# A change to a kernel

A Trainium2 kernel in raw Bass. Each change is traced through the code before it is run; then its result is given, and at the end why.

## The inputs

From the reference program:

~~~python
D_MODEL = 1024
BATCH = 1
SEQ = 2048
DEPTH = 1
DEC_BATCH = 8
DEC_SEQ = 4
PAST_LEN = 16384
PAGE_SIZE = 128
N_META = 16
D_MIX = D_MODEL
D_POOL = D_MIX // 2
D_REC = D_MIX - D_POOL
POOL_WINDOWS = (2, 4, 8, 16)
N_POOL_GROUPS = len(POOL_WINDOWS)
POOL_GROUP = D_POOL // N_POOL_GROUPS
POOL_BUF = max(POOL_WINDOWS) - 1
REC_HEAD_F = 128
N_REC_HEADS = D_REC // REC_HEAD_F
REC_HEAD_I = D_REC // N_REC_HEADS
REC_CHUNK = 64
D_FF = 2816
CONV_W = 3
D_IN = D_POOL + 4 * D_REC
EPS = 1e-6
kernel_name = 'hymba_pool_hgrn2_convffn_step'
_drawn_inputs = setup_inputs
def setup_inputs(seed: int = 0) -> dict:
    key = jax.random.key(seed)
    ks = jax.random.split(key, 21)
    nrm = lambda k, shape, s: jax.random.normal(k, shape, jnp.float32) * s
    return {
        'x_prompt': nrm(ks[0], (BATCH, SEQ, D_MODEL), 1.0),
        'x_sample': nrm(ks[1], (DEC_BATCH, DEC_SEQ, D_MODEL), 1.0),
        'state_pool': nrm(ks[2], (DEPTH, DEC_BATCH, POOL_BUF, D_POOL), 1.0),
        'state_rec': nrm(ks[3], (DEPTH, DEC_BATCH, N_REC_HEADS, REC_HEAD_F, REC_HEAD_I), 0.3),
        'state_conv': nrm(ks[4], (DEPTH, DEC_BATCH, CONV_W - 1, D_FF), 1.0),
        'meta_tokens': nrm(ks[5], (N_META, D_MODEL), 1.0),
        'norm1_g': 1.0 + nrm(ks[6], (DEPTH, D_MODEL), 0.02),
        'w_in': nrm(ks[7], (DEPTH, D_MODEL, D_IN), D_MODEL ** -0.5),
        'w_pool': nrm(ks[8], (DEPTH, N_POOL_GROUPS, POOL_GROUP, POOL_GROUP), POOL_GROUP ** -0.5),
        'pool_scale': 1.0 + nrm(ks[9], (DEPTH, D_POOL), 0.02),
        'lb_raw': nrm(ks[10], (DEPTH, D_REC), 0.1),
        'rec_norm_g': 1.0 + nrm(ks[11], (DEPTH, REC_HEAD_I), 0.02),
        'w_out': nrm(ks[12], (DEPTH, D_MIX, D_MODEL), D_MIX ** -0.5),
        'norm2_g': 1.0 + nrm(ks[13], (DEPTH, D_MODEL), 0.02),
        'w_a': nrm(ks[14], (DEPTH, D_MODEL, D_FF), D_MODEL ** -0.5),
        'w_b': nrm(ks[15], (DEPTH, D_MODEL, D_FF), D_MODEL ** -0.5),
        'conv_w': nrm(ks[16], (DEPTH, CONV_W, D_FF), CONV_W ** -0.5),
        'conv_b': nrm(ks[17], (DEPTH, D_FF), 0.01),
        'w_down': nrm(ks[18], (DEPTH, D_FF, D_MODEL), D_FF ** -0.5),
        'final_g': 1.0 + nrm(ks[19], (D_MODEL,), 0.02),
    }
def setup_inputs(seed=0):
    import zlib
    import numpy as np
    out = dict(_drawn_inputs(seed))
    spreads = {}
    factors = {'meta_tokens': 4.452,
     'pool_scale': 5.268,
     'rec_norm_g': 6.982,
     'norm2_g': 2.751,
     'conv_b': 8.0,
     'final_g': 2.843}
    for name, (base, spread) in spreads.items():
        noise = np.random.default_rng([zlib.crc32(name.encode()), seed]).standard_normal(out[name].shape)
        drawn = base * np.exp(spread * noise) if base else spread * noise
        out[name] = __import__('jax').numpy.asarray(drawn.astype(out[name].dtype))
    for name, factor in factors.items():
        out[name] = (out[name] * factor).astype(out[name].dtype)
    return out
~~~

## The kernel

This version passes the check below. Parts that the changes do not touch are left out, as marked.

~~~python
from contextlib import ExitStack, contextmanager
import numpy as np
import concourse.bass as bass
from concourse import mybir
F32 = mybir.dt.float32
F32R = mybir.dt.float32r
ALU = mybir.AluOpType
ACT = mybir.ActivationFunctionType
P = 128
D_MODEL = 1024
SEQ = 2048
DEC_BATCH = 8
# ... lines 13 to 16 left out
HEADS = 4
# ... lines 18 to 24 left out
BLOCK = 512
BLOCKS = SEQ // BLOCK
TILES = BLOCK // P
# ... lines 28 to 35 left out
LEVELS = 7
# ... lines 37 to 52 left out
C_IDENT = 0
C_MASK = C_IDENT + P
C_RESET = C_MASK + (1 + LEVELS) * P
# ... lines 56 to 60 left out
def shape_tables():
# ... lines 62 to 67 left out
    for n in range(LEVELS):
# ... lines 69 to 88 left out
        self.engine, self.sem, self.base, self.n = engine, sem, 0, 0
# ... lines 90 to 102 left out
def trunk_step(nc, x_prompt, x_sample, state_pool, state_rec, state_conv, meta_tokens, vectors, w_in, w_pool,
               w_out, w_a, w_b, w_down, final_g, tables,
               y_prompt, y_sample, pool_prompt, rec_prompt, conv_prompt, pool_sample, rec_sample, conv_sample):
    with ExitStack() as ctx:
# ... lines 107 to 112 left out
        x_tok = sb("x_tok", [P, TILES + 1, D_MODEL])
# ... lines 114 to 140 left out
        ps = ctx.enter_context(nc.psum_tensor("ps", [P, 8, 512], F32))
        ident = tab[:, C_IDENT:C_IDENT + P]
        masks = tab[:, C_MASK:C_MASK + (1 + LEVELS) * P]
# ... lines 144 to 146 left out
        def part(at, *shape):
            n = int(np.prod(shape))
            v = arena[:, at:at + n]
            if len(shape) == 2:
                return v.rearrange("p (a b) -> p a b", a=shape[0])
            if len(shape) == 3:
                return v.rearrange("p (a b c) -> p a b c", a=shape[0], b=shape[1])
            return v
# ... lines 155 to 167 left out
        v_tok = part(9280, TILES + 1, 512)
# ... lines 169 to 173 left out
        m_lv = [part(11840, LEVELS, BLOCK), part(15424, LEVELS, BLOCK)]
        dec = part(19008, 2, BLOCK)
        yg = part(11840, TILES, 512)
        hyg = part(13888, HEADS * HEAD)
        u_sum = part(23902, 2, POOL_BUF + BLOCK)
        a_all = part(20062, (1 + LEVELS) * P)
        a_sum = part(21086, 4 * P)
        a_two = part(21086, 2, 2 * P)
        kd_tok = part(21598, 2, P)
        kd = part(21854, 2, BLOCK)
        qe = part(22878, 2, BLOCK)
        hu_ext = part(15424, SEQS, EXT)
        hu_sum = part(15703, 2, SEQS * EXT)
        pool_rows = part(16261, 512)
        u_rows = part(16773, HEADS * SAMPLES)
        pool_in = part(16901, HEADS * DEC_BATCH * POOL_BUF)
        s0 = [part(19008, DEC_BATCH, P), part(17392, DEC_BATCH, P)]
# ... lines 191 to 235 left out
        dec_ready, dec_exp, kd_ready, eg_ready, qe_ready, lv_ready = (
            sem("dec_ready"), sem("dec_exp"), sem("kd_ready"), sem("eg_ready"), sem("qe_ready"), sem("lv_ready"))
        a_done, a_masked, at_ready, kdt_done, kdt_ready, o_done, su_done, s_ready = (
            sem("a_done"), sem("a_masked"), sem("at_ready"), sem("kdt_done"), sem("kdt_ready"),
            sem("o_done"), sem("su_done"), sem("s_ready"))
# ... lines 241 to 261 left out
        x2_ready, hx2_ready, out_ready, hout_ready = (
            sem("x2_ready"), sem("hx2_ready"), sem("out_ready"), sem("hout_ready"))
        y_stored = [sem(f"y_stored{t}") for t in range(TILES)]
        stored, last_t, last_taken = sem("stored"), sem("last_t"), sem("last_taken")
        block = ctx.enter_context(nc.Block())
        def u_ext(hd):
            return part(20062, POOL_BUF + BLOCK) if hd else x_tok[:, TILES, 0:POOL_BUF + BLOCK]
        def win(w):
            return slice(w * P, (w + 1) * P)
        def main(t):
            return slice(HEAD + P * t, HEAD + P * (t + 1))
        def f_bank(head, hd):
            return 4 + head
        def two_banks(head):
# ... lines 276 to 303 left out
        def exponent(engine, b, h, i):
            g = g_t[:, h, HEAD:WIDE]
            if i == 1:
                if not (isinstance(b, int) and h == 0):
                    engine.wait_ge(kd_ready, 4 * b + h)
            elif not (isinstance(b, int) and h == 0 and i == 0):
                engine.wait_ge(lv_ready, LEVELS * (4 * b + h) + max(i - 1, 0))
            if i == LEVELS:
                gw = g.rearrange("p (w t) -> p w t", t=P)
                engine.tensor_tensor(dec[:, i % 2, :].rearrange("p (w t) -> p w t", t=P),
                                gw[:, :, P - 1:P].broadcast_to([P, TILES, P]), gw, ALU.subtract).then_inc(dec_ready, 1)
            else:
                exponents(engine, dec[:, i % 2, :], g, 2 ** i, BLOCK).then_inc(dec_ready, 1)
        @block.sync
        def _(sp):
            def split(u):
                return w_split[u] if isinstance(u, int) else w_split[bass.ds(u, 1)].rearrange("a p n -> (a p) n")
# ... lines 321 to 323 left out
            def unit(b, slot, u, fours, dst, src, kept=None):
                if not (isinstance(b, int) and isinstance(u, int) and u < 4):
                    sp.wait_ge(unit_done, b * UNITS + u - 3)
                    if isinstance(b, int):
                        sp.wait_ge(split_stored[slot], 16 * fours)
                    elif isinstance(u, int) and u < 4:
                        sp.wait_ge(split_stored[slot], 16 * (UNITS // 4))
                if not isinstance(b, int):
# ... lines 332 to 335 left out
                if isinstance(u, int) and u == 3:
                    keep(0, 0)
                if not isinstance(u, int) or u >= 3:
# ... lines 339 to 346 left out
            def body(b):
                for s in range(4):
                    unit(b, s, U_F + s, U_F // 4, raw(s, KD), w_in_t[:, :, 1024 + s * P:1024 + (s + 1) * P])
                if isinstance(b, int):
# ... lines 351 to 353 left out
                if not isinstance(b, int):
# ... lines 355 to 357 left out
                if not isinstance(b, int):
                    for t in range(TILES):
                        sp.wait_ge(y_stored[t], 16 * b)
                        sp.dma_start(x_tok[:, t, :], x_prompt[bass.ds(b * BLOCK + P * t, P), :]).then_inc(
# ... lines 362 to 366 left out
                for m in range(8):
                    n, i = (m // 4, m % 4) if isinstance(b, int) else (m // 2 % 2, m % 2 + 2 * (m // 4))
# ... lines 369 to 374 left out
                for n in range(2):
                    cols = slice(n * 512, (n + 1) * 512)
                    for j in range(2):
# ... lines 378 to 380 left out
                        if (n, j) == (0, 1 if isinstance(b, int) else 0):
                            if isinstance(b, int):
# ... lines 383 to 394 left out
            def store_y(b):
                for t in range(TILES):
                    sp.wait_ge(out_ready, 4 * b + t + 1)
                    sp.dma_start(y_prompt[bass.ds(b * BLOCK + P * t, P), :], x_tok[:, t, :]).then_inc(y_stored[t], 16)
# ... lines 399 to 405 left out
            for t in range(TILES):
                sp.dma_start(x_tok[:, t, :], x_prompt[P * t:P * (t + 1), :]).then_inc(x_loaded[t], 16)
                if t == 0:
                    sp.dma_start(tab[:, 0:P], tables[:, 0:P]).then_inc(ident_loaded, 16)
                if t == 1:
                    sp.dma_start(x_tok[0:N_META, TILES, :], meta_tokens).then_inc(hx_loaded, 16)
                    sp.dma_start(x_tok[N_META:HEAD, TILES, :], x_sample).then_inc(hx_loaded, 16)
# ... lines 413 to 418 left out
            for h in range(HEADS):
                sp.wait_ge(s_ready, BLOCKS * HEADS * TILES)
# ... lines 421 to 429 left out
        def _(pool):
# ... lines 431 to 445 left out
            def ahead(b):
                for h in (1, 2, 3) if isinstance(b, int) else (2, 3):
                    if h == 1:
                        pool.wait_ge(rec_stored[0], 16 * HEADS // 2)
                    for i in range(1 + LEVELS):
# ... lines 451 to 459 left out
        def _(pe):
# ... lines 461 to 464 left out
            def weights(b, u, s, fours):
                if isinstance(b, int):
# ... lines 467 to 494 left out
            def rows_turned(t, half, to):
                    for k in range(4):
                        last = nc.tensor.transpose(
                            ps[:, to, k * P:(k + 1) * P],
                            xn[:, t % 2, (4 * half + k) * P:(4 * half + k + 1) * P], ident)
                    last.then_inc(xt_done, 1)
            def head_transposes(w):
                pe.wait_ge(hxn_ready, w + 1)
                for k in range(KD):
                    last = nc.tensor.transpose(ps[:, w, k * HEAD:(k + 1) * HEAD], xn[0:HEAD, w, k * P:(k + 1) * P],
                                               ident[0:HEAD, 0:HEAD])
# ... lines 506 to 515 left out
            def feature_tile(b, u, banks):
                weights(b, u, u % 4, u // 4)
                if isinstance(banks, tuple):
# ... lines 519 to 539 left out
            def out_by_token(b):
# ... lines 541 to 555 left out
                pe.wait_ge(s_ready, 16 * b + 16)
# ... lines 557 to 577 left out
            def y_transposes(b, hd):
                for t in range(TILES):
# ... lines 580 to 582 left out
                    for h in range(HEADS):
                        last = nc.tensor.transpose(ps[:, y_bank(t, hd), win(h)], o_tok[:, t, win(h)], ident)
# ... lines 585 to 627 left out
            def attention(b, hd):
                def scores(i):
# ... lines 630 to 632 left out
                    if w == 0:
                        pe.wait_ge(lv_ready, LEVELS * (4 * b + h + 1))
                    if not (isinstance(n, int) and n < 2):
# ... lines 636 to 639 left out
                    for l in range(1 + LEVELS):
                        out = ps[:, 2 * (i % 2) + l // 4, win(l % 4)]
                        if l == 0:
                            last = nc.tensor.matmul(out, k_t[:, h, c], q_t[:, h, c], start=True, stop=True)
                        else:
                            m = m_lv[h % 2][:, l - 1, win(w)]
                            last = nc.tensor.matmul(out, m, m, start=True, stop=True)
                    last.then_inc(a_done, 1)
                def kd_transposed(i):
                    h, w, n = i // TILES, i % TILES, 16 * b + i
                    if w == 0:
                        pe.wait_ge(kd_ready, 4 * b + h + 1)
                        pe.wait_ge(qe_ready, 4 * b + h + 1)
                    if not (isinstance(n, int) and n < 1):
                        pe.wait_ge(kdt_ready, n)
                    if not (isinstance(n, int) and n < 2):
                        pe.wait_ge(s_ready, n - 1)
                    nc.tensor.transpose(ps[:, 5, 0:P], kd[:, h % 2, win(w)], ident).then_inc(kdt_done, 1)
                def outputs(i):
                    h, w, n = i // TILES, i % TILES, 16 * b + i
                    hc = win(h)
                    o = ps[:, 4, 0:P]
                    pe.wait_ge(at_ready, n + 1)
                    if not (isinstance(n, int) and n < 1):
                        pe.wait_ge(o_taken, n)
                    for l in range((1 + LEVELS) // 2 if hd else (1 + LEVELS) // 4):
                        nc.tensor.matmul(o, (a_sum if hd else a_two[:, i % 2, :])[:, win(l)], v_tok[:, w, hc], start=l == 0,
                                         stop=False)
# ... lines 668 to 674 stand in the diff
                if hd:
                    pe.wait_ge(u_rows_ready, 1)
                scores(1)
                pe.wait_ge(v_taken, 4 * b + 4)
                kd_transposed(0)
                for i in range(HEADS * TILES):
                    if i + 1 < HEADS * TILES:
                        kd_transposed(i + 1)
                    outputs(i)
                    ahead = hd and i in GATE_BEHIND[1] and i == TILES - 2
                    if ahead:
                        gate_tile(b, hd, GATE_BEHIND[hd][i])
                    if not hd and i in U_BEHIND:
                        u_tile(b, U_BEHIND[i])
                    if not hd and i in GATE_BEHIND[0]:
                        gate_tile(b, 0, GATE_BEHIND[0][i])
                    if i + 2 < HEADS * TILES:
                        scores(i + 2)
                    if hd and i in GATE_BEHIND[1] and not ahead:
                        gate_tile(b, hd, GATE_BEHIND[hd][i])
                    if i in PRODUCT_BEHIND:
                        pool_product(b, hd, PRODUCT_BEHIND[i])
            def u_tile(b, g):
                if g == 3:
                    pe.wait_ge(u_taken, 4 * b + 2)
                feature_tile(b, U_U + g, u_bank(g))
            def gate_tile(b, hd, g):
                if hd:
                    pe.wait_ge(*((gate_taken, g) if g else (u_taken, 4)))
# ... lines 704 to 722 left out
            def head_attention():
                for h in range(HEADS):
                    hc = win(h)
# ... lines 726 to 738 left out
                    nc.tensor.transpose(ps[0:HEAD, 5, 0:P], h_kd, ident).then_inc(hkdt_done, 1)
# ... lines 740 to 752 left out
                    nc.tensor.matmul(ps[:, 4, N_META:HEAD], v_tok[0:HEAD, TILES, hc], ha_t[0:HEAD, N_META:HEAD],
                                     start=False, stop=True, skip_group_check=True)
                    last = nc.tensor.matmul(ps[:, 4, 0:N_META], v_tok[0:HEAD, TILES, hc], ha_t[0:HEAD, 0:N_META],
# ... lines 756 to 761 left out
                    for n0 in range(0, SEQS, 4):
                        m = min(4, SEQS - n0)
                        last = nc.tensor.matmul(ps[:, 1 + n0 // 4, 0:m * P], kd_tok[0:HEAD, 0, :],
# ... lines 765 to 767 left out
                    nc.tensor.transpose(ps[0:HEAD, 4, 0:P], o_feat, ident).then_inc(ho_done, 1)
            def body(b, hd):
# ... lines 770 to 784 left out
                if hd:
                    pe.wait_ge(small_loaded, 16)
                    pe.wait_ge(pool_state_loaded, 16)
                    for g in range(HEADS):
                        last = nc.tensor.transpose(ps[:, 3, g * 120:(g + 1) * 120],
                                                   pool_rows[0:120, g * P:(g + 1) * P], ident[0:120, 0:120])
# ... lines 791 to 799 left out
                if hd:
                    pe.wait_ge(u_taken, 4)
                    for g in range(HEADS):
                        last = nc.tensor.transpose(ps[0:SAMPLES, 3, g * P:(g + 1) * P],
                                                   u_rows[:, g * SAMPLES:(g + 1) * SAMPLES], ident)
# ... lines 805 to 808 left out
                if hd:
# ... lines 810 to 815 left out
                    pe.wait_ge(s_ready, 16)
                    for h in range(HEADS):
                        last = nc.tensor.transpose(ps[:, 5, h * HEAD:(h + 1) * HEAD],
                                                   o_tok[0:HEAD, TILES, h * P:(h + 1) * P], ident[0:HEAD, 0:HEAD])
                    last.then_inc(hxt_done, 1)
                    first_out()
                    pe.wait_ge(s_ready, 16)
# ... lines 823 to 827 left out
            def up(b, hd):
# ... lines 829 to 851 left out
                def head_first():
# ... lines 853 to 869 left out
                    for f in range(FT):
                        last = nc.tensor.transpose(ps[:, 7, f * 16:(f + 1) * 16], conv_rows[0:16, f * P:(f + 1) * P],
                                                   ident[0:16, 0:16])
# ... lines 873 to 879 left out
                def head_pair(j):
                    for r in range(2):
                        taken = 2 if isinstance(j, int) else 2 * j + r - 1
# ... lines 883 to 899 left out
            def conv_out_half(half):
# ... lines 901 to 905 left out
                for f in range(11 * half, 11 * half + 11):
                    last = nc.tensor.transpose(ps[0:16, CONV_OUT_BANKS[f % 11 // 4], win(f % 11 % 4)], conv_out[:, f, :], ident)
# ... lines 908 to 974 left out
            nc.tensor.transpose(ps[:, 7, 0:V_END], vec_rows[0:V_END, :], ident[0:V_END, 0:V_END]).then_inc(setup_t, 1)
# ... lines 976 to 980 left out
            for g in range(HEADS):
                last = nc.tensor.transpose(ps[0:POOL_BUF, 0, g * P:(g + 1) * P], u_hist[:, g, :], ident)
            last.then_inc(last_t, 1)
            for f in range(FT):
                last = nc.tensor.transpose(ps[0:2, 1 + f // 4, (f % 4) * P:(f % 4 + 1) * P], conv_hist[:, f, :], ident)
            last.then_inc(last_t, 1)
        @block.scalar
        def _(act):
            own = Order(act, act_order)
            def square(x, t, n):
                if not (isinstance(n, int) and n == 0):
                    act.wait_ge(squared, n)
                nc.scalar.activation(junk, x[:, t, :], ACT.Square, accum_out=sumsq[:, t:t + 1]).then_inc(squared, 1)
            def head_square(n):
                act.wait_ge(squared, n)
                nc.scalar.activation(junk[0:HEAD, :], x_tok[0:HEAD, TILES, :], ACT.Square,
# ... lines 997 to 1002 left out
            def rows_hi(n, t, own_buffers=False):
                buf = t32_first[t] if own_buffers else t32
                for half in range(2):
                    act.wait_ge(t32_ready, 2 * (n + t) + half + 1)
                    nc.scalar.copy(h_hi[:, 4 * half:4 * half + 4, main(t)],
                                   buf[:, half, :].rearrange("p (k n) -> p k n", k=4)).then_inc(h_hi_ready, 1)
            def head_hi(w):
                act.wait_ge(ht32_ready, w + 1)
                nc.scalar.copy(h_hi[:, :, 0:HEAD], t32_head.rearrange("p (k n) -> p k n", k=KD)
                               ).then_inc(hh_hi_ready, 1)
            def cast(*units):
                for u in units:
                    act.wait_ge(w_loaded[u % 4], 16 * (u // 4 + 1))
                    nc.scalar.copy(w_hi[:, u % 4, :], w_raw[:, u % 4, 0, :]).then_inc(w_cast, 1)
            def decays(b, h, steps):
                for i in steps:
                    act.wait_ge(dec_ready, 8 * (4 * b + h) + i + 1)
                    nc.scalar.activation(dec[:, i % 2, :], dec[:, i % 2, :], ACT.Exp).then_inc(dec_exp, 1)
                    if i == LEVELS:
                        g = g_t[:, h, HEAD:WIDE]
                        if not (isinstance(b, int) and h == 0):
                            act.wait_ge(s_ready, 16 * b if h < 2 else 16 * b + 4 * (h - 1))
# ... lines 1025 to 1037 left out
            def head_recurrence(take_u):
                take_u(0)
                for h in range(HEADS):
# ... lines 1041 to 1043 left out
                    nc.scalar.copy(kd_tok[0:HEAD, 0, :], ps[0:HEAD, 5, 0:P]).then_inc(hkdt_ready, 1)
# ... lines 1045 to 1051 left out
                    nc.scalar.copy(o_feat, ps[:, 4, 0:HEAD]).then_inc(hof_ready, 1)
                    act.wait_ge(ho_done, h + 1)
                    nc.scalar.copy(o_tok[0:HEAD, TILES, win(h)], ps[0:HEAD, 4, 0:P]).then_inc(ho_taken, 1)
# ... lines 1055 to 1057 left out
                    nc.scalar.activation(o_junk[0:HEAD, :], o_tok[0:HEAD, TILES, win(h)], ACT.Square,
# ... lines 1059 to 1062 left out
            def body(b, hd):
# ... lines 1064 to 1089 left out
                if hd:
# ... lines 1091 to 1094 left out
                    decays(b, 0, range(6, 1 + LEVELS))
                    cast(13)
                else:
                    for h in range(2):
                        decays(b, h, range(1 + LEVELS))
                if hd:
                    act.wait_ge(kd_ready, 1)
                    head_states(0)
                act.wait_ge(unit_done, UNITS * b + U_V + 4)
                if hd:
                    nc.scalar.copy(v_tok[0:HEAD, TILES, :], ps[0:HEAD, v_bank(TILES, 1), :])
                for t in range(TILES):
                    nc.scalar.copy(v_tok[:, t, :], ps[:, v_bank(t, hd), :]).then_inc(v_taken, 1)
                if hd:
                    head_decays(0)
                def take_gate(g):
                    act.wait_ge(unit_done, UNITS * b + U_GATE + g + 1)
                    act.wait_ge(eg_ready, 4 * b + g + 1)
                    if hd:
                        nc.scalar.copy(gate_t[:, g, FRONT], ps[:, 6, 0:CUT])
                        nc.scalar.copy(gate_t[:, g, BACK], ps[:, 7, HEAD:CUT]).then_inc(gate_taken, 1)
                    else:
                        nc.scalar.copy(gate_t[:, g, HEAD:WIDE], ps[:, 6 + g % 2, :]).then_inc(gate_taken, 1)
# ... lines 1118 to 1120 left out
                def take_u(g):
# ... lines 1122 to 1124 left out
                    if hd:
                        he = hu_ext
                        nc.scalar.copy(he[:, 0, POOL_BUF:EXT], ps[:, 6, 0:N_META])
                        nc.scalar.copy(he[:, 1:SEQS, POOL_BUF:POOL_BUF + DEC_SEQ],
                                       ps[:, 6, N_META:HEAD].rearrange("p (n t) -> p n t", t=DEC_SEQ))
                        nc.scalar.copy(u_rows[:, g * SAMPLES:(g + 1) * SAMPLES], ps[:, 6, N_META:HEAD])
                        nc.scalar.copy(u_ext(hd)[:, POOL_BUF:POOL_BUF + BLOCK].rearrange("p (a n) -> p a n", a=2),
                                       ps[:, 6:8, HEAD:CUT]).then_inc(u_taken, 1)
                    else:
                        nc.scalar.copy(u_ext(hd)[:, POOL_BUF:POOL_BUF + BLOCK], ps[:, u_bank(g), :]).then_inc(u_taken, 1)
# ... lines 1135 to 1151 left out
                if hd:
                    take_gate(0)
                    act.wait_ge(u_rows_t, 1)
                    nc.scalar.copy(pool_rows[0:SAMPLES, :], ps[0:SAMPLES, 3, :]).then_inc(u_rows_ready, 1)
                    act.wait_ge(u_rows_ready, 1)
                    act.dma_start(pool_sample[:, POOL_BUF - DEC_SEQ:POOL_BUF, :], pool_rows[0:SAMPLES, :]).then_inc(
                        u_rows_ready, 16)
                    act.wait_ge(ho_squared, HEADS)
                def kd_tokens(i):
                    n = 16 * b + i
                    act.wait_ge(kdt_done, n + 1)
                    if not (isinstance(n, int) and n < 2):
                        act.wait_ge(su_done, n - 1)
                    nc.scalar.copy(kd_tok[:, i % 2, :], ps[:, 5, 0:P]).then_inc(kdt_ready, 1)
                kd_tokens(0)
                for i in range(HEADS * TILES):
                    h, w, n = i // TILES, i % TILES, 16 * b + i
                    if i + 1 < HEADS * TILES:
                        kd_tokens(i + 1)
                    act.wait_ge(o_done, n + 1)
                    nc.scalar.copy(o_tok[:, w, win(h)], ps[:, 4, 0:P]).then_inc(o_taken, 1)
                    act.wait_ge(o_taken, n + 1)
                    if not (isinstance(n, int) and n == 0):
                        act.wait_ge(o_squared, n)
                    nc.scalar.activation(o_junk[:, :], o_tok[:, w, win(h)], ACT.Square,
                                         accum_out=osumsq[:, w, h:h + 1]).then_inc(o_squared, 1)
# ... lines 1178 to 1198 left out
                for t in range(TILES):
                    act.wait_ge(yg_ready, 4 * b + t + 1)
                    nc.scalar.copy(h_hi[:, 4:8, main(t)], yg[:, t, :].rearrange("p (k n) -> p k n", k=4)).then_inc(
                        y_hi, 1)
                if hd:
                    act.wait_ge(hyg_ready, 1)
                    nc.scalar.copy(h_hi[:, 4:8, 0:HEAD], hyg.rearrange("p (k n) -> p k n", k=4)
# ... lines 1206 to 1211 left out
                def tile_square(t):
                    act.wait_ge(x1_ready, 4 + t + 1 if hd else 8 * b + 2 * (t + 1))
                    square(x_tok, t, 12 * b + 4 + t)
# ... lines 1215 to 1228 left out
                def up_take(j, r, early, ready, value):
# ... lines 1230 to 1238 left out
                    nc.scalar.copy(a_ext[:, r, 2:2 + BLOCK], ps[:, r, :])
                    nc.scalar.activation(conv[:, r, :], ps[:, r, :], ACT.Identity, bias=bias, scale=w2).then_inc(
                        a_taken, 1)
                def head_take(j, r, early, bias, w2):
# ... lines 1243 to 1249 left out
                    own.mark(nc.scalar.copy(hae[:, 0, 2:2 + N_META], ps[:, front, 0:N_META]))
                    own.mark(nc.scalar.copy(hae[:, 1:SEQS, 2:2 + DEC_SEQ],
                                            ps[:, front, N_META:HEAD].rearrange("p (n t) -> p n t", t=DEC_SEQ)))
                    for piece, cols in up_main(early, r, 0):
                        nc.scalar.copy(like(a_ext[:, r, 2 + cols.start:2 + cols.stop], piece), piece)
# ... lines 1255 to 1283 left out
                def conv_out_rows(half):
                    act.wait_ge(conv_out_t, half + 1)
                    for i in range(3):
                        m = (4, 4, 3)[i] * P
                        at = (11 * half + 4 * i) * P
                        last = nc.scalar.copy(conv_rows[0:16, at:at + m], ps[0:16, CONV_OUT_BANKS[i], 0:m])
                    last.then_inc(conv_out_taken, 1)
                def split(n, i, kk, first):
# ... lines 1292 to 1304 left out
                    nc.scalar.copy(act_hi[:, kk, lo:WIDE],
# ... lines 1306 to 1343 left out
                for t in range(TILES):
                    act.wait_ge(x2_ready, 8 * b + 4 + t + 1)
                    square(x_tok, t, 12 * b + 12 + t)
# ... lines 1347 to 1350 left out
                if hd:
                    act.wait_ge(hout_ready, 1)
                    act.dma_start(y_sample, x_tok[N_META:HEAD, TILES, :]).then_inc(hout_ready, 16)
            def scaled(t):
                nc.scalar.activation(xn[:, t % 2, :], x_tok[:, t, :], ACT.Copy, scale=rstd[:, t:t + 1]).then_inc(xn_ready, 1)
            nc.scalar.preload_act_table_set("natural_log_exp_and_others")
            act.wait_ge(sums_cleared, 2)
            for t in range(2):
                act.wait_ge(x_loaded[t], 16)
                square(x_tok, t, t)
# ... lines 1361 to 1369 left out
            nc.scalar.activation(xn[0:HEAD, 0, :], x_tok[0:HEAD, TILES, :], ACT.Copy,
# ... lines 1371 to 1375 left out
            for t in range(2, TILES):
                act.wait_ge(x_loaded[t], 16)
                square(x_tok, t, t)
# ... lines 1379 to 1392 left out
            nc.scalar.copy(last_rows[0:POOL_BUF, :], ps[0:POOL_BUF, 0, :]).then_inc(last_taken, 1)
            act.wait_ge(last_t, 2)
            for i in range(6):
                m = min(4, FT - 4 * i) * P
                last = nc.scalar.copy(conv_rows[0:2, 4 * i * P:4 * i * P + m], ps[0:2, 1 + i, 0:m])
# ... lines 1398 to 1403 left out
        def _(dve):
            own = Order(dve, dve_order)
            v = nc.vector
            def root(x, y, t, mean, ready, guess, gvalue, src, told=False):
                own.settle()
                v.tensor_scalar(x, src, mean, EPS, ALU.mult, ALU.add).then_inc(ready, 1)
                root_step(x, y, t, guess, gvalue, told)
            def root_step(x, y, t, guess, gvalue, told=False):
# ... lines 1412 to 1416 left out
                own.mark(v.tensor_scalar(t, t, -0.5, 1.5, ALU.mult, ALU.add))
# ... lines 1418 to 1427 left out
            def rows(n, w, x, t, bank0, ahead=True):
                banks = bank0 if isinstance(bank0, tuple) else (bank0, bank0 + 1)
# ... lines 1430 to 1459 left out
            def head_scaled(w):
                v.tensor_scalar(xn[0:HEAD, w, :], x_tok[0:HEAD, TILES, :], rstd[0:HEAD, TILES:TILES + 1], None,
# ... lines 1462 to 1471 left out
            def gate_bounds():
# ... lines 1473 to 1479 left out
                own.mark(v.tensor_scalar(lb[:, 1, :], lb[:, 0, :], -1.0, 1.0, ALU.mult, ALU.add))
# ... lines 1481 to 1502 left out
            def residual_and_norm(b, hd):
# ... lines 1504 to 1506 left out
                if hd:
                    half_residual(0, 1, 0, U_OUT + 4, x1_ready, hx1_ready)
                    dve.wait_ge(hx1_product, 1)
                    v.tensor_tensor(x_tok[0:HEAD, TILES, c], x_tok[0:HEAD, TILES, c], ps[0:HEAD, FIRST_HALF_BANKS[TILES], :],
                                    ALU.add).then_inc(hx1_ready, 1)
# ... lines 1512 to 1519 left out
                def add(t):
                    if hd:
                        v.tensor_tensor(x_tok[:, t, c], x_tok[:, t, c], ps[:, FIRST_HALF_BANKS[t], :], ALU.add).then_inc(
                            x1_ready, 1)
                    else:
                        x = x_tok[:, t, :].rearrange("p (n c) -> p n c", n=2)
                        v.tensor_tensor(x, x, ps[:, 2 * t:2 * t + 2, :], ALU.add).then_inc(x1_ready, 2)
                for t in range(2):
                    dve.wait_ge(x1_product, 2 * b + t + 1)
                    add(t)
# ... lines 1530 to 1535 left out
                    scaled(n, x_tok, t)
                    if hd and not t:
                        head_rows(1)
                for t in range(2):
                    if hd:
                        first_rows(n, 1, t, banks[t])
                    else:
                        rows(n, 1, x_tok, t, banks[t], False)
                dve.wait_ge(unit_done, UNITS * b + U_OUT + 8)
                for t in range(2, TILES):
                    add(t)
# ... lines 1547 to 1550 left out
                for t in range(2, TILES):
                    scaled(n, x_tok, t)
# ... lines 1553 to 1561 left out
                for t in range(2, TILES):
                    rows(n, 1, x_tok, t, banks[t], False)
# ... lines 1564 to 1570 left out
            def forget_gates(b, hd):
                lo = 0 if hd else HEAD
                c = slice(lo, WIDE)
                def clamp(h):
                    dve.wait_ge(unit_done, UNITS * b + U_F + h + 1)
                    front, back = two_banks(h)
                    for z, cols in ((ps[:, front, 0:CUT], FRONT), (ps[:, back, HEAD:CUT], BACK)) if hd else (
                            (ps[:, f_bank(h, hd), :], slice(HEAD, WIDE)),):
                        v.tensor_scalar(f_u[:, h % 2, cols], z, -40.0, None, ALU.max)
                        last = v.tensor_scalar(f_low[:, h % 2, cols], z, 40.0, 0.0, ALU.add, ALU.min)
                    last.then_inc(f_taken, 1)
                def cumulate(h):
# ... lines 1583 to 1587 left out
                    own.mark(v.tensor_tensor(low, low, f_lb[:, h % 2, c], ALU.add))
                    own.settle()
                    v.tensor_tensor_scan(g_t[:, h, c], reset[:, c], low, 0.0, ALU.mult, ALU.add).then_inc(g_ready, 1)
                def keys(h):
                    dve.wait_ge(f_exp, 4 * b + h + 1)
                    u, r, step = f_u[:, h % 2, c], f_r[:, h % 2, c], f_one[:, h % 2, c]
                    own.mark(v.scalar_tensor_tensor(out=step, in0=u, scalar=1.0, in1=r, op0=ALU.add, op1=ALU.mult))
                    own.settle()
                    own.mark(v.scalar_tensor_tensor(out=r, in0=step, scalar=-2.0, in1=r, op0=ALU.add, op1=ALU.mult))
# ... lines 1597 to 1613 left out
            def window_sums(src, bufs, size, g, dims):
                now, shift = src, 1
                for i in range(g + 1):
# ... lines 1617 to 1620 left out
                    own.mark(v.tensor_tensor(dims(nxt, start, size), dims(now, start, size),
                                             dims(now, start - shift, size - shift), ALU.add))
# ... lines 1623 to 1715 left out
            def head_attention():
                dve.wait_ge(v_taken, 4)
                for h in range(HEADS):
                    if h:
                        dve.wait_ge(hs_done, h)
                    for n0 in range(0, SEQS, 4):
                        m = min(4, SEQS - n0)
                        last = v.tensor_tensor(
                            v_seq[n0 // 4][0:HEAD, :, :],
                            v_tok[0:HEAD, TILES, win(h)].unsqueeze(1).broadcast_to([HEAD, m, P]),
# ... lines 1726 to 1731 left out
                    v.tensor_reduce(ha_t[0:HEAD, :], ha_all[0:HEAD, :].rearrange("p (l t) -> p t l", t=HEAD),
                                    mybir.AxisListType.X, ALU.add).then_inc(hat_ready, 1)
# ... lines 1734 to 1741 left out
            def states_updated(h):
                dve.wait_ge(hs_done, h + 1)
                v.tensor_copy(state[:, h, :], ps[:, 1, 0:P])
                for n in range(DEC_BATCH):
                    c = N_META + n * DEC_SEQ + DEC_SEQ - 1
                    i = n + 1
                    last = v.scalar_tensor_tensor(out=s0[h % 2][:, n, :], in0=s0[h % 2][:, n, :],
                                                  scalar=h_dec[h % 2][:, 1, c:c + 1],
                                                  in1=ps[:, 1 + i // 4, (i % 4) * P:(i % 4 + 1) * P], op0=ALU.mult,
                                                  op1=ALU.add)
# ... lines 1752 to 1757 left out
                v.tensor_tensor(ol, halves(k)[0], el, ALU.mult)
                return v.tensor_tensor(orr, halves(q)[1], er, ALU.mult)
            def operand(b, h, i):
                q, k = q_t[:, h, HEAD:WIDE], k_t[:, h, HEAD:WIDE]
                n = 16 * b + (0 if h < 2 else 4 * (h - 1))
                if i in (0, LEVELS) and not (isinstance(n, int) and n == 0):
                    dve.wait_ge(su_done if i else a_done, n)
                dve.wait_ge(dec_exp, 8 * (4 * b + h) + i + 1)
                if i < LEVELS:
                    level_operand(m_lv[h % 2][:, i, :], dec[:, i % 2, :], k, q, 2 ** i, BLOCK).then_inc(lv_ready, 1)
                    return
                v.tensor_tensor(kd[:, h % 2, :], k, dec[:, i % 2, :], ALU.mult).then_inc(kd_ready, 1)
                dve.wait_ge(eg_ready, 4 * b + h + 1)
                v.scalar_tensor_tensor(out=qe[:, h % 2, :], in0=q, scalar=Q_SCALE, in1=qe[:, h % 2, :], op0=ALU.mult,
                                       op1=ALU.mult).then_inc(qe_ready, 1)
            def operands(b, h):
                dve.wait_ge(q_taken, 4 * b + 4)
                exponent(dve, b, h, 0)
                for i in range(1 + LEVELS):
                    if i < LEVELS:
                        exponent(dve, b, h, i + 1)
                    operand(b, h, i)
                    if isinstance(b, int) and i in (2, 5, LEVELS):
                        weight_low({2: 11, 5: 12, LEVELS: 13}[i])
            def attention(b, hd):
                def masked(i):
                    n = 16 * b + i
                    dve.wait_ge(a_done, n + 1)
                    if not (isinstance(n, int) and n == 0):
# ... lines 1787 to 1790 left out
                    if hd:
                        if n:
                            dve.wait_ge(o_done, n)
                        v.tensor_tensor(a_sum, a_all[:, 0:4 * P], a_all[:, 4 * P:8 * P], ALU.add).then_inc(at_ready, 1)
                        return
                    own.mark(v.tensor_tensor(a_all[:, 0:4 * P], a_all[:, 0:4 * P], a_all[:, 4 * P:8 * P], ALU.add))
                    own.settle()
                    dve.wait_ge(o_done, n - 1 if i else n)
                    v.tensor_tensor(a_two[:, i % 2, :], a_all[:, 0:2 * P], a_all[:, 2 * P:4 * P], ALU.add).then_inc(
                        at_ready, 1)
                masked(0)
                for i in range(HEADS * TILES):
                    h, w, n = i // TILES, i % TILES, 16 * b + i
                    if i + 1 < HEADS * TILES:
                        masked(i + 1)
                    dve.wait_ge(su_done, n + 1)
                    if not (isinstance(n, int) and n == 0):
                        dve.wait_ge(s_ready, n)
                    v.scalar_tensor_tensor(out=state[:, h, :], in0=state[:, h, :], scalar=g_end[:, h, w:w + 1],
                                           in1=ps[:, 5, P:2 * P], op0=ALU.mult, op1=ALU.add).then_inc(s_ready, 1)
                    for g in LOW_BEHIND[hd].get(i, ()):
                        pool_low(b, hd, g)
                    if not hd and i in POOLED_BEHIND:
                        pool_group(b, hd, POOLED_BEHIND[i])
                    if i in AHEAD[hd]:
                        head, steps = AHEAD[hd][i]
                        for step in steps:
                            operand(b, head, step)
            def mixer_output(b, hd):
# ... lines 1820 to 1825 left out
                for t in (list(range(TILES)) if not hd else [TILES] + list(range(TILES))):
                    rows = slice(0, P) if t < TILES else slice(0, HEAD)
                    for h in range(HEADS):
                        ot = o_tok[rows, t, win(h)]
# ... lines 1830 to 1853 left out
            def half_residual(b, hd, n, unit, ready, hready):
# ... lines 1855 to 1861 left out
                for t in range(TILES):
                    v.tensor_tensor(x_tok[:, t, c], x_tok[:, t, c], ps[:, to(t), :], ALU.add).then_inc(ready, 1)
                    if hd and t == 0:
                        v.tensor_tensor(x_tok[0:HEAD, TILES, c], x_tok[0:HEAD, TILES, c],
                                        ps[0:HEAD, to(TILES), :], ALU.add).then_inc(hready, 1)
            def up(b, hd):
# ... lines 1868 to 1872 left out
                def tile(j, r, first, last=False):
# ... lines 1874 to 1877 left out
                    if hd:
# ... lines 1879 to 1888 left out
                        own.mark(v.scalar_tensor_tensor(out=hcv, in0=hae[:, :, 1:1 + N_META], scalar=w1, in1=hcv,
                                                        op0=ALU.mult, op1=ALU.add))
                        own.settle()
                        v.scalar_tensor_tensor(out=hcv, in0=hae[:, :, 0:N_META], scalar=w0, in1=hcv,
                                               op0=ALU.mult, op1=ALU.add).then_inc(hconv_ready, 1)
# ... lines 1894 to 1897 left out
                    own.mark(v.scalar_tensor_tensor(out=cv, in0=ae[:, 1:1 + BLOCK], scalar=w1, in1=cv, op0=ALU.mult,
                                                    op1=ALU.add))
                    own.settle()
                    v.scalar_tensor_tensor(out=cv, in0=ae[:, 0:BLOCK], scalar=w0, in1=cv, op0=ALU.mult,
                                           op1=ALU.add).then_inc(conv_ready, 1)
# ... lines 1903 to 1937 left out
            def down(b, hd):
# ... lines 1939 to 1945 left out
                v.tensor_scalar(var[:, :], sumsq[:, :], 1.0 / D_MODEL, EPS, ALU.mult, ALU.add).then_inc(var_ready, 1)
# ... lines 1947 to 1960 left out
            def final_norm(b, hd):
# ... lines 1962 to 1967 left out
                for t in range(TILES):
                    v.scalar_tensor_tensor(out=x_tok[:, t, :], in0=x_tok[:, t, :], scalar=rstd[:, t:t + 1],
                                           in1=fg, op0=ALU.mult, op1=ALU.mult).then_inc(out_ready, 1)
                if hd:
                    x = x_tok[0:HEAD, TILES, :]
# ... lines 1973 to 2033 left out
~~~

## The check

Each version is built for the chip and then run in the instruction-level simulator with its race detector on. The run must end, and the outputs must be finite and agree with the reference within bounds. A version can fail by a data race, a semaphore race, a deadlock, NaN or inf, wrong values, a read of memory that it has not written, or a refusal by the build. The simulator fills memory that was never written with NaN and refuses most reads of bytes that still belong to an earlier tile.

## Change 1, to the kernel above

~~~diff
--- before.py
+++ after.py
@@ -668,7 +668,7 @@
                     if not (isinstance(n, int) and n < 1):
                         pe.wait_ge(s_ready, n)
                     nc.tensor.matmul(o, qe[:, h % 2, win(w)], state[:, h, :], start=False, stop=True).then_inc(o_done, 1)
-                    pe.wait_ge(kdt_ready, n + (2 if i + 1 < HEADS * TILES else 1))
+                    pe.wait_ge(kdt_ready, n + 1)
                     nc.tensor.matmul(ps[:, 5, P:2 * P], kd_tok[:, i % 2, :], v_tok[:, w, hc], start=True,
                                      stop=True).then_inc(su_done, 1)
                 scores(0)
~~~

### Trace

1. There is one hunk, in `outputs(i)` on the PE queue. `pe.wait_ge(kdt_ready, n + (2 if i + 1 < HEADS * TILES else 1))` becomes `pe.wait_ge(kdt_ready, n + 1)`. It gates the state-update matmul, which writes `ps[:, 5, P:2 * P]` and reads `kd_tok[:, i % 2, :]` and `v_tok`. Semaphore: `kdt_ready`. Bank: 5. With 4 heads and 4 tiles, i runs 0..15 and n = 16b + i. For i = 0..14 the threshold drops from n+2 to n+1; for i = 15 it is unchanged.

2. Operand question: is `kd_tok[:, i % 2, :]` filled before the matmul reads it? ACT's `kd_tokens(i)` ends `nc.scalar.copy(kd_tok[:, i % 2, :], ps[:, 5, 0:P]).then_inc(kdt_ready, 1)`, once per trip, so copy i brings the count to n+1. At i = 0, b = 0 the wait is for 1, met by the copy into slot 0. At i = 7 it is for 8, slot 1. The operand is covered.

3. Slot reuse: `kd_tokens(i+2)` overwrites the slot used by trip i. With n' = n+2 its wait is `su_done >= n'-1 = n+1`, so matmul i has finished. That closes on `act.wait_ge(su_done, n - 1)`.

4. Deadlock and semaphore race: the new threshold is lower on a count that only ACT's in-order copies raise in this loop, so no new cycle can form and no other engine's increment can meet it in the printed loop.

5. Bank 5 question: what else touches that bank when the matmul runs? PE order in the loop is `kd_transposed(i + 1)`, then `outputs(i)`. The transpose writes `ps[:, 5, 0:P]` and raises `kdt_done` to n+2. ACT then runs `kd_tokens(i+1)`, which waits for `kdt_done >= n+2` and `su_done >= n`, and reads `ps[:, 5, 0:P]`. That read spans all 128 partitions of bank 5, and so does the matmul's write of columns P to 2P. The bytes are disjoint; the bank and quadrants are the same.

6. Trip i = 0, b = 0: PE issues transposes 0 and 1, the second after `kdt_ready >= 1`. In `outputs(0)` it waits for `at_ready >= 1`, issues the bank 4 matmuls, then waits for `kdt_ready >= 1`, already met, and issues the write to bank 5. ACT's copy 1 needs only `kdt_done >= 2` and may be reading at that time. The old wait for 2 put that copy before the write.

7. Could another wait in `outputs(i)` imply copy i+1? Take i = 7, b = 0, n = 7. `o_taken >= 7` is raised by ACT's trip 6, ahead of `kd_tokens(8)` in ACT's queue. `at_ready >= 8` comes from DVE's `masked(7)`, whose printed waits are on `a_done` and `o_done`; its left-out lines 1787 to 1790 are not seen. `s_ready >= 7` comes from DVE after `su_done >= 7`, trip 6. None of these printed waits carries copy 8, whose completion takes `kdt_ready` to 9. The write waits for 8 only.

8. In the other direction, does ACT's copy i+1 wait for matmul i? Its `su_done >= n` covers only matmul i-1; matmul i raises the count to n+1. Neither side orders the other. The next transpose, `kd_transposed(i + 2)`, does wait for `kdt_ready >= n+2`, but it comes after the matmul on PE.

9. Last trip, i = 15: no transpose 16 is issued, and n+1 covers the final copy. Only trips 0 to 14 are exposed, in every block.

10. Does disjointness of columns save it? The Trainium skill's PSUM page says a TensorE write and a ScalarE read in one bank and quadrant collide even at different addresses, that the hardware does not arbitrate, and that guarding must be by bank and quadrant. `kd_transposed` follows this too: it waits on `s_ready` before writing columns 0:P while DVE reads P:2P. So the accesses of step 5 are a genuine unordered conflict, although in practice ACT may often finish first while PE waits for `at_ready`.

11. Weighing: operands, slots and counts close; the bank 5 pair does not. It is first met at i = 0, PE's `su` matmul against ACT's copy of `kd_tokens(1)`. Values would probably come out right in the simulator's timing, so the forecast is a race report for a PSUM bank conflict. The remaining doubt is whether the detector judges this by ordering or by actual overlap in time.

Verdict before the run: it fails with a data race (chance of passing: 8 in 100).

### Result

The version failed with a data race.

~~~text
PsumBankConflict: PSUM bank conflict (core 0): Activation READ(ps) and the earlier PE WRITE(ps) both use PSUM bank 5, partitions 0-31, and nothing orders them: the earlier instruction is PE instruction #897 and engine Activation is only synchronized with PE instructions through #891.
Prior Instruction I-2316 :  PE Matmult wait:S[kdt_ready]>=1 out=[dt.float32@ps_set+2688:[[4096, 128], [1, 128]]] in=[dt.float32@arena_set+9280:[[24956, 128], [1, 128]], dt.float32@arena_set+21598:[[24956, 128], [1, 128]]] start_tensor_calc=True stop_tensor_calc=True tile_size=(128, 128) tile_position=(0, 0)  update:S[su_done]++1
Current Instruction I-7203 : ACT TensorCopy wait:S[kdt_done]>=2 out=[dt.float32@arena_set+21726:[[24956, 128], [1, 128]]] in=[dt.float32@ps_set+2560:[[4096, 128], [1, 128]]]  update:S[kdt_ready]++1
~~~

## Trying a fix

Steps 5 to 8 found it: PE #897, the matmul behind `S[kdt_ready]>=1`, and ACT's `S[kdt_done]>=2` copy share bank 5; Activation knows PE only through #891. Repair: order matmul i, copy i+1, DVE's read i, keeping the lowered wait.

~~~diff
--- before.py
+++ after.py
@@ -1161,6 +1161,6 @@
                     n = 16 * b + i
                     act.wait_ge(kdt_done, n + 1)
-                    if not (isinstance(n, int) and n < 2):
-                        act.wait_ge(su_done, n - 1)
+                    if not (isinstance(n, int) and n < 1):
+                        act.wait_ge(su_done, n)
                     nc.scalar.copy(kd_tok[:, i % 2, :], ps[:, 5, 0:P]).then_inc(kdt_ready, 1)
                 kd_tokens(0)
@@ -1805,4 +1805,5 @@
                         masked(i + 1)
                     dve.wait_ge(su_done, n + 1)
+                    dve.wait_ge(kdt_ready, n + (2 if i + 1 < HEADS * TILES else 1))
                     if not (isinstance(n, int) and n == 0):
                         dve.wait_ge(s_ready, n)
~~~

Copy i+1 now follows matmul i, and DVE's state read follows that copy, so no two engines meet in bank 5. The matmul needs only copy i, so no cycle shows: ACT's next wait, `o_done`, already needed nearly the same progress, and DVE's read already followed copy i+1 before the change. Each next increment is ordered after the wait it could disturb. The left-out lines leave a small risk. Chance of passing: 90 in 100.

The patched version passed the check.

The pass bears out the cause, though not on a chip. The patch cures the fault: matmul i, copy i+1 and DVE's read i now stand in that order. The lowered wait stays. Given up is the freedom of copy i+1 to run before matmul i, for instance while PE waits for `at_ready`. The two hunks were run only together, so the DVE wait is not proven needed by a run. By the printed code it is needed: with the ACT wait alone, copy i+1 and DVE's read of `ps[:, 5, P:2 * P]` both follow matmul i, and no printed wait orders the two. No other printed place needs mending.

## Why change 1 failed

The deciding rule, from the Trainium skill's PSUM page, is that PSUM is guarded by bank and quadrant, not by address. Before the change, the extra count in `n + (2 if i + 1 < HEADS * TILES else 1)` put ACT's read ahead of the write.

If the two overlap on a chip, that page reports error 1004 and mostly wrong data for the reader; not run here.

The trace in hindsight. Steps 6 to 8 decided it, and they hold: the pair they name for trip 0 is the one reported, with no order either way.

Step 7 left lines 1787 to 1790 open; "nothing orders them" settles that no hidden wait helped trip 0. The same words settle step 11's doubt: the detector judges by ordering. Step 11's guess that values "would probably come out right" was not tested by a run. Step 5 left out a second pair: the old count also put copy i+1 before DVE's read of bank 5, which waits for `su_done >= n + 1`. The lowered count dropped that order too, and the wait added on DVE restores it.

To carry over. When a wait on a PSUM evacuation count is lowered, check besides the operand's readiness whether the old count also kept another engine's access to the same bank and quadrant, even at other columns, apart from the write and from the reads that follow it.
